# Moving the last quarter of the adaptive-modulation products (the FFN gate) from the input projection into the output projection, with removal of the log print

A Trainium2 kernel in Tile, reviewed for correctness before it was run.

## The reference

~~~python
import jax
import jax.numpy as jnp
from jax import lax
import numpy as np
D_MODEL = 2048
BATCH = 1
SEQ = 512
DEPTH = 1
GRID_W = 64
CTX_LEN = 256
EPS = 1e-6
NEG_INF = -1e30
CONV_CH = D_MODEL // 4
CONV_K = 31
NA_HEADS = 16
NA_HD = D_MODEL // 32
NA_DIM = NA_HEADS * NA_HD
NA_KH_MAX = 8
NA_KW = 16
NA_QB = 16
NA_KB = 32
HG_HEADS = 4
HG_DK = D_MODEL // 16
HG_DV = HG_DK
HG_DIM = HG_HEADS * HG_DK
HG_CHUNK = 64
MIX_DIM = CONV_CH + NA_DIM + HG_DIM
OFF_NA = 2 * CONV_CH
OFF_HG = OFF_NA + 3 * NA_DIM
IN_DIM = OFF_HG + 5 * HG_DIM
N_GROUPS = 4
EXP_PER_GROUP = 8
N_EXPERTS = N_GROUPS * EXP_PER_GROUP
TOP_K = 2
D_EXPERT = D_MODEL // 4
MOE_BLOCK = 128
kernel_name = "hybrid_conv_natten_hgrn2_hmoe_dit"
def _rmsnorm(x, g):
    xf = x.astype(jnp.float32)
    y = xf * lax.rsqrt(jnp.mean(xf * xf, axis=-1, keepdims=True) + EPS)
    return (y * g.astype(jnp.float32)).astype(x.dtype)
def _layernorm(x, g, b):
    xf = x.astype(jnp.float32)
    mu = jnp.mean(xf, axis=-1, keepdims=True)
    var = jnp.mean(jnp.square(xf - mu), axis=-1, keepdims=True)
    y = (xf - mu) * lax.rsqrt(var + EPS) * g.astype(jnp.float32) + b.astype(jnp.float32)
    return y.astype(x.dtype)
def _conv_module(u, w_dw, b_dw, ln_g, ln_b):
    a, gate = jnp.split(u, 2, axis=-1)
    h = a * jax.nn.sigmoid(gate)
    h = lax.conv_general_dilated(
        h, w_dw[:, None, :].astype(h.dtype), window_strides=(1,),
        padding=[(CONV_K // 2, CONV_K // 2)],
        dimension_numbers=("NWC", "WIO", "NWC"), feature_group_count=CONV_CH)
    h = h + b_dw.astype(h.dtype)
    return jax.nn.silu(_layernorm(h, ln_g, ln_b))
def _na_col_tables():
    nb = GRID_W // NA_QB
    qcol = np.arange(GRID_W).reshape(nb, NA_QB)
    kstart = np.clip(np.arange(nb) * NA_QB - NA_KW // 2, 0, GRID_W - NA_KB)
    kcol = kstart[:, None] + np.arange(NA_KB)[None, :]
    wstart = np.clip(qcol - NA_KW // 2, 0, GRID_W - NA_KW)
    dcol = kcol[:, None, :] - qcol[:, :, None]
    ok = (kcol[:, None, :] >= wstart[:, :, None]) & (kcol[:, None, :] < wstart[:, :, None] + NA_KW)
    dcol_idx = np.clip(dcol + NA_KW - 1, 0, 2 * NA_KW - 2)
    return kcol, dcol_idx, ok
def _na_latent(q, k, v, kc, vc, rpb):
    B, T, H, hd = q.shape
    rows = T // GRID_W
    kh = min(NA_KH_MAX, rows)
    nb = GRID_W // NA_QB
    kcol, dcol_idx, ok = _na_col_tables()
    scale = hd ** -0.5
    col_bias = jnp.where(ok, rpb.astype(jnp.float32)[:, :, dcol_idx], NEG_INF)
    qg = jnp.moveaxis(q.reshape(B, rows, nb, NA_QB, H, hd), 1, 0)
    kg = k.reshape(B, rows, GRID_W, H, hd)
    vg = v.reshape(B, rows, GRID_W, H, hd)
    def row_block(args):
        r, q_r = args
        sr = jnp.clip(r - kh // 2, 0, rows - kh)
        k_b = lax.dynamic_slice_in_dim(kg, sr, kh, axis=1)[:, :, kcol]
        v_b = lax.dynamic_slice_in_dim(vg, sr, kh, axis=1)[:, :, kcol]
        drow = sr + jnp.arange(kh) - r
        bias = jnp.take(col_bias, drow + NA_KH_MAX - 1, axis=1).transpose(0, 2, 3, 1, 4)
        s_win = jnp.einsum("bjqhd,brjkhd->bhjqrk", q_r, k_b).astype(jnp.float32) * scale + bias[None]
        s_ctx = jnp.einsum("bjqhd,bchd->bhjqc", q_r, kc).astype(jnp.float32) * scale
        s = jnp.concatenate([s_win.reshape(B, H, nb, NA_QB, kh * NA_KB), s_ctx], axis=-1)
        p = jax.nn.softmax(s, axis=-1).astype(v.dtype)
        p_win = p[..., : kh * NA_KB].reshape(B, H, nb, NA_QB, kh, NA_KB)
        p_ctx = p[..., kh * NA_KB:]
        return (jnp.einsum("bhjqrk,brjkhd->bjqhd", p_win, v_b)
                + jnp.einsum("bhjqc,bchd->bjqhd", p_ctx, vc))
    o = lax.map(row_block, (jnp.arange(rows), qg))
    return jnp.moveaxis(o, 0, 1).reshape(B, T, H * hd)
def _ctx_attn(q, k, v):
    B, L, H, hd = q.shape
    s = jnp.einsum("bqhd,bkhd->bhqk", q, k).astype(jnp.float32) * hd ** -0.5
    p = jax.nn.softmax(s, axis=-1).astype(v.dtype)
    return jnp.einsum("bhqk,bkhd->bqhd", p, v).reshape(B, L, H * hd)
def _heads(a):
    B, T, _ = a.shape
    return a.astype(jnp.float32).reshape(B, T, HG_HEADS, -1).transpose(0, 2, 1, 3)
def _hgrn_gates(z, lb):
    logf = jnp.logaddexp(jnp.log(lb), jnp.log1p(-lb) + jax.nn.log_sigmoid(z))
    return logf, -jnp.expm1(logf)
def _hgrn_scan(q, k, v, logf, s0):
    B, H, T, DK = q.shape
    DV = v.shape[-1]
    n = T // HG_CHUNK
    def chunks(a):
        return a.reshape(B, H, n, HG_CHUNK, a.shape[-1]).transpose(2, 0, 1, 3, 4)
    tri = jnp.tril(jnp.ones((HG_CHUNK, HG_CHUNK), dtype=bool))[:, :, None]
    def step(S, inp):
        qc, kc, vc, lf = inp
        b = jnp.cumsum(lf, axis=2)
        diff = b[:, :, :, None, :] - b[:, :, None, :, :]
        decay = jnp.exp(jnp.where(tri, diff, -jnp.inf))
        att = jnp.einsum("bhtk,bhsk,bhtsk->bhts", qc, kc, decay)
        o = (jnp.einsum("bhts,bhsv->bhtv", att, vc)
             + jnp.einsum("bhtk,bhkv->bhtv", qc * jnp.exp(b), S))
        b_last = b[:, :, -1, :]
        S = (jnp.exp(b_last)[..., None] * S
             + jnp.einsum("bhsk,bhsv->bhkv", kc * jnp.exp(b_last[:, :, None, :] - b), vc))
        return S, o
    S, o = lax.scan(step, s0, (chunks(q), chunks(k), chunks(v), chunks(logf)))
    return o.transpose(1, 2, 0, 3, 4).reshape(B, H, T, DV), S
def _hgrn_readout(o, g, norm_g):
    B, H, T, DV = o.shape
    o = o * lax.rsqrt(jnp.mean(o * o, axis=-1, keepdims=True) + EPS)
    o = o.transpose(0, 2, 1, 3).reshape(B, T, H * DV) * norm_g.astype(jnp.float32)
    return (o * jax.nn.silu(g.astype(jnp.float32))).astype(g.dtype)
def _hgrn_branch(ul, uc, lb, norm_g, with_ctx):
    def prep(u):
        q, i, zf, zb, g = jnp.split(u, 5, axis=-1)
        return jax.nn.silu(_heads(q)), _heads(i), _heads(zf), _heads(zb), g
    ql, il, zfl, zbl, gl = prep(ul)
    qc, ic, zfc, zbc, gc = prep(uc)
    lb = lb.astype(jnp.float32)
    lb_f = lb[0].reshape(HG_HEADS, 1, HG_DK)
    lb_b = lb[1].reshape(HG_HEADS, 1, HG_DK)
    s0 = jnp.zeros((ul.shape[0], HG_HEADS, HG_DK, HG_DV), jnp.float32)
    def flip(a):
        return a[:, :, ::-1]
    lf, kf = _hgrn_gates(zfc, lb_f)
    oc_f, sc_f = _hgrn_scan(qc, kf, ic, lf, s0)
    lf, kf = _hgrn_gates(zfl, lb_f)
    ol_f, _ = _hgrn_scan(ql, kf, il, lf, sc_f)
    lbk, kb = _hgrn_gates(flip(zbc), lb_b)
    oc_b, sc_b = _hgrn_scan(flip(qc), kb, flip(ic), lbk, s0)
    lbk, kb = _hgrn_gates(flip(zbl), lb_b)
    ol_b, _ = _hgrn_scan(flip(ql), kb, flip(il), lbk, sc_b)
    out_l = _hgrn_readout(ol_f + flip(ol_b), gl, norm_g)
    out_c = _hgrn_readout(oc_f + flip(oc_b), gc, norm_g) if with_ctx else None
    return out_l, out_c
def _hier_moe(h, w_rg, b_rg, w_re, b_re, w1, w3, w2):
    N, D = h.shape
    pg = jax.nn.softmax((h @ w_rg).astype(jnp.float32) + b_rg.astype(jnp.float32), axis=-1)
    p_grp, grp = lax.top_k(pg, 1)
    le = ((h @ w_re).astype(jnp.float32) + b_re.astype(jnp.float32)).reshape(N, N_GROUPS, EXP_PER_GROUP)
    le = jnp.take_along_axis(le, grp[:, :, None], axis=1)[:, 0]
    p_exp, idx = lax.top_k(jax.nn.softmax(le, axis=-1), TOP_K)
    p_exp = p_exp / jnp.sum(p_exp, axis=-1, keepdims=True)
    eid = (grp * EXP_PER_GROUP + idx).reshape(-1).astype(jnp.int32)
    wt = (p_grp * p_exp).reshape(-1)
    A = N * TOP_K
    tok = jnp.arange(A, dtype=jnp.int32) // TOP_K
    nblk = -(-A // MOE_BLOCK) + N_EXPERTS
    P = nblk * MOE_BLOCK
    cnt = jax.ops.segment_sum(jnp.ones((A,), jnp.int32), eid, num_segments=N_EXPERTS)
    pcnt = (cnt + MOE_BLOCK - 1) // MOE_BLOCK * MOE_BLOCK
    pend = jnp.cumsum(pcnt)
    pstart = pend - pcnt
    start = jnp.cumsum(cnt) - cnt
    order = jnp.argsort(eid)
    se = eid[order]
    dst = pstart[se] + (jnp.arange(A, dtype=jnp.int32) - start[se])
    slot_tok = jnp.full((P,), N, jnp.int32).at[dst].set(tok[order])
    slot_w = jnp.zeros((P,), jnp.float32).at[dst].set(wt[order])
    blk_e = jnp.minimum(jnp.searchsorted(pend, jnp.arange(nblk, dtype=jnp.int32) * MOE_BLOCK, side="right"),
                        N_EXPERTS - 1)
    hpad = jnp.concatenate([h, jnp.zeros((1, D), h.dtype)], axis=0)
    xs = hpad[slot_tok].reshape(nblk, MOE_BLOCK, D)
    def expert_block(args):
        e, xb = args
        return (jax.nn.silu(xb @ w1[e]) * (xb @ w3[e])) @ w2[e]
    ys = lax.map(expert_block, (blk_e, xs)).reshape(P, D)
    ys = ys * slot_w.astype(ys.dtype)[:, None]
    return jax.ops.segment_sum(ys, slot_tok, num_segments=N + 1)[:N]
def setup_inputs(seed: int = 0) -> dict:
    key = jax.random.key(seed)
    ks = jax.random.split(key, 26)
    f32 = jnp.float32
    D = D_MODEL
    inv = D ** -0.5
    def nrm(k, shape, s):
        return jax.random.normal(k, shape, f32) * s
    return {
        "x": nrm(ks[0], (BATCH, SEQ, D), 1.0),
        "c": nrm(ks[1], (BATCH, D), 1.0),
        "ctx": nrm(ks[2], (BATCH, CTX_LEN, D), 1.0),
        "c_ctx": nrm(ks[3], (D,), 1.0),
        "w_ada": nrm(ks[4], (DEPTH, D, 6 * D), 0.5 * inv),
        "b_ada": nrm(ks[5], (DEPTH, 6 * D), 0.02),
        "g_mix": 1.0 + nrm(ks[6], (DEPTH, D), 0.02),
        "g_ffn": 1.0 + nrm(ks[7], (DEPTH, D), 0.02),
        "w_in": nrm(ks[8], (DEPTH, D, IN_DIM), inv),
        "conv_w": nrm(ks[9], (DEPTH, CONV_K, CONV_CH), CONV_K ** -0.5),
        "conv_b": nrm(ks[10], (DEPTH, CONV_CH), 0.02),
        "conv_ln_g": 1.0 + nrm(ks[11], (DEPTH, CONV_CH), 0.02),
        "conv_ln_b": nrm(ks[12], (DEPTH, CONV_CH), 0.02),
        "na_rpb": nrm(ks[13], (DEPTH, NA_HEADS, 2 * NA_KH_MAX - 1, 2 * NA_KW - 1), 0.1),
        "hgrn_lb": nrm(ks[14], (DEPTH, 2, HG_DIM), 0.5),
        "hgrn_norm_g": 1.0 + nrm(ks[15], (DEPTH, HG_DIM), 0.02),
        "w_out": nrm(ks[16], (DEPTH, MIX_DIM, D), MIX_DIM ** -0.5),
        "w_router_group": nrm(ks[17], (DEPTH, D, N_GROUPS), inv),
        "b_router_group": nrm(ks[18], (DEPTH, N_GROUPS), 0.01),
        "w_router_expert": nrm(ks[19], (DEPTH, D, N_EXPERTS), inv),
        "b_router_expert": nrm(ks[20], (DEPTH, N_EXPERTS), 0.01),
        "w_exp_gate": nrm(ks[21], (DEPTH, N_EXPERTS, D, D_EXPERT), inv),
        "w_exp_up": nrm(ks[22], (DEPTH, N_EXPERTS, D, D_EXPERT), inv),
        "w_exp_down": nrm(ks[23], (DEPTH, N_EXPERTS, D_EXPERT, D), D_EXPERT ** -0.5),
        "g_final": 1.0 + nrm(ks[24], (D,), 0.02),
    }
def reference(x, c, ctx, c_ctx, w_ada, b_ada, g_mix, g_ffn, w_in, conv_w, conv_b, conv_ln_g,
              conv_ln_b, na_rpb, hgrn_lb, hgrn_norm_g, w_out, w_router_group, b_router_group,
              w_router_expert, b_router_expert, w_exp_gate, w_exp_up, w_exp_down, g_final):
    B, T, D = x.shape
    L = ctx.shape[1]
    lbs = jnp.cumsum(jax.nn.softmax(hgrn_lb.astype(jnp.float32), axis=0), axis=0)
    lbs = lbs - lbs[:1]
    sc_lat = jax.nn.silu(c)
    sc_ctx = jax.nn.silu(c_ctx)
    xl, xc = x, ctx
    for l in range(DEPTH):
        with_ctx = l < DEPTH - 1
        mod_l = (sc_lat @ w_ada[l] + b_ada[l])[:, None, :]
        mod_c = (sc_ctx @ w_ada[l] + b_ada[l])[None, None, :]
        sh1_l, s1_l, ga1_l, sh2_l, s2_l, ga2_l = jnp.split(mod_l, 6, axis=-1)
        sh1_c, s1_c, ga1_c, sh2_c, s2_c, ga2_c = jnp.split(mod_c, 6, axis=-1)
        hl = _rmsnorm(xl, g_mix[l]) * (1.0 + s1_l) + sh1_l
        hc = _rmsnorm(xc, g_mix[l]) * (1.0 + s1_c) + sh1_c
        ul = hl @ w_in[l]
        uc = hc @ w_in[l]
        conv_l = _conv_module(ul[..., :OFF_NA], conv_w[l], conv_b[l], conv_ln_g[l], conv_ln_b[l])
        qa, ka, va = [a.reshape(B, T, NA_HEADS, NA_HD) for a in jnp.split(ul[..., OFF_NA:OFF_HG], 3, axis=-1)]
        qcx, kcx, vcx = [a.reshape(B, L, NA_HEADS, NA_HD) for a in jnp.split(uc[..., OFF_NA:OFF_HG], 3, axis=-1)]
        na_l = _na_latent(qa, ka, va, kcx, vcx, na_rpb[l])
        hg_l, hg_c = _hgrn_branch(ul[..., OFF_HG:], uc[..., OFF_HG:], lbs[l], hgrn_norm_g[l], with_ctx)
        xl = xl + ga1_l * (jnp.concatenate([conv_l, na_l, hg_l], axis=-1) @ w_out[l])
        if with_ctx:
            conv_c = _conv_module(uc[..., :OFF_NA], conv_w[l], conv_b[l], conv_ln_g[l], conv_ln_b[l])
            na_c = _ctx_attn(qcx, kcx, vcx)
            xc = xc + ga1_c * (jnp.concatenate([conv_c, na_c, hg_c], axis=-1) @ w_out[l])
        hl = (_rmsnorm(xl, g_ffn[l]) * (1.0 + s2_l) + sh2_l).reshape(B * T, D)
        if with_ctx:
            hc = (_rmsnorm(xc, g_ffn[l]) * (1.0 + s2_c) + sh2_c).reshape(B * L, D)
            tokens = jnp.concatenate([hl, hc], axis=0)
        else:
            tokens = hl
        f = _hier_moe(tokens, w_router_group[l], b_router_group[l], w_router_expert[l],
                      b_router_expert[l], w_exp_gate[l], w_exp_up[l], w_exp_down[l])
        xl = xl + ga2_l * f[: B * T].reshape(B, T, D)
        if with_ctx:
            xc = xc + ga2_c * f[B * T:].reshape(B, L, D)
    return _rmsnorm(xl, g_final)
_drawn_inputs = setup_inputs
def setup_inputs(seed=0):
    import zlib
    import numpy as np
    out = dict(_drawn_inputs(seed))
    spreads = {}
    factors = {'ctx': 2.679,
     'b_ada': 2.992,
     'g_mix': 8.0,
     'g_ffn': 4.912,
     'conv_b': 33.758,
     'conv_ln_g': 24.355,
     'conv_ln_b': 23.146,
     'na_rpb': 8.0,
     'hgrn_norm_g': 8.0,
     'b_router_group': 7.736,
     'b_router_expert': 8.0,
     'g_final': 8.318}
    for name, (base, spread) in spreads.items():
        noise = np.random.default_rng([zlib.crc32(name.encode()), seed]).standard_normal(out[name].shape)
        drawn = base * np.exp(spread * noise) if base else spread * noise
        out[name] = jnp.asarray(drawn.astype(out[name].dtype))
    for name, factor in factors.items():
        out[name] = (out[name] * factor).astype(out[name].dtype)
    return out
~~~

## The kernel before

This version passed the check below.

Parts that the change does not touch are left out, as marked.

~~~python
from collections import deque
from contextlib import ExitStack
import concourse.bass as bass
import concourse.tile as tile
from concourse import mybir
from concourse._compat import with_exitstack
F32 = mybir.dt.float32
F32R = mybir.dt.float32r
BF16 = mybir.dt.bfloat16
U8 = mybir.dt.uint8
AF = mybir.ActivationFunctionType
ALU = mybir.AluOpType
AX = mybir.AxisListType
PSUM = bass.MemoryType.PSUM
P = 128
D = 2048
KT = D // P
T = 512
L = 256
S = T + L
ROWS = 8
CK = 31
HC = 4
NHEAD = 16
NE = 32
NL = 4 + NE
CAP = 64
EPS = 1e-6
RUN = 265
NSTART = 6
LEAD = 2
SUMS = (3, 6, 9)
TICK, TICK2, SPLIT, OP, MOST = 2.75, 4.15, 0.85, 0.95, 3
LOG=1
STEP, LEVEL, ATTN = 0.3, 3.0, -0.7
JOB = {"gate": 0.7, "zf": 1.4, "zb": 1.4, "k": 2.2, "q": 1.4}
NW = 6
SPLITS = {0: (4,), 1: (5,), 2: (6, 7), 4: (8,), 5: (9,), 6: (10, 11), 8: (12,), 9: (13,), 10: (14,), 11: (15,)}
STEPS = (0, 3, 3, 2, 2, 1, 1, 1, 1, 1, 1, 0, 0)
FIRST = (6, 4, 4, 2)
BOTH = ("k", "v", "zf", "zb", "i")
HEAD = ("zf", "zb", "i", "hq", "g")
MIX_ORDER = [0, 1, 2, 3, 12, 13, 14, 15, 4, 5, 6, 7, 8, 9, 10, 11]
@with_exitstack
def hybrid_block_kernel(ctx: ExitStack, tc: tile.TileContext, I, out):
    nc = tc.nc
    s_order = ctx.enter_context(ExitStack())
    s_order.enter_context(tc.manual_schedule())
    const = ctx.enter_context(tc.tile_pool(name="const", bufs=1))
    psum = ctx.enter_context(tc.tile_pool(name="psum", bufs=4, space=PSUM))
    def mmbank(name):
        return psum.tile([P, 512], F32, name=name, tag="mm")
    def bank(name):
        return psum.tile([P, 512], F32, name=name, tag="bg")
    s_work, s_x = (ctx.enter_context(ExitStack()) for _ in range(2))
    slab = ctx.enter_context(tc.tile_pool(name="slab", bufs=1))
    work = s_work.enter_context(tc.tile_pool(name="work", bufs=1))
    xpool = s_x.enter_context(tc.tile_pool(name="xpool", bufs=1, side="right"))
    vec = work.tile([P, I["vec"].shape[1]], F32, name="vec")
    nc.sync.dma_start(vec, I["vec"])
    cf = const.tile([P, 256], F32, name="cf")
    nc.sync.dma_start(cf, I["cf"])
    onesc = work.tile([P, P], F32, name="onesc")
# ... lines 64 to 77 left out
    sc = work.tile([P, KT, 2], F32, name="sc")
    nc.scalar.activation(sc, c_in, AF.Silu)
    mods = const.tile([P, 6, KT, 2], F32, name="mods")
    warm = const.tile([P, 1], F32, name="warm")
# ... lines 82 to 88 left out
    def t2(name, dtype=F32, shape=None):
        return work.tile(shape or [P, 512], dtype, name=name, tag="t2", bufs=27)
    def t1(name, dtype=F32, shape=None):
        return work.tile(shape or [P, 256], dtype, name=name, tag="t1", bufs=7)
    def raw(name, shape=None):
        return slab.tile(shape or [P, 512], F32, name=name, tag="raw", bufs=6)
    def small(name, w=1):
        return work.tile([P, w], F32, name=name, tag=f"s{w}", bufs=8)
    def split_tiles(n):
        return [slab.tile([P, n], F32R, name=name, tag=name, bufs=2) for name in ("wh", "wl")]
# ... lines 99 to 107 left out
    cs = work.tile([P, KT, 32], F32, name="cs", tag="bias", bufs=2)
# ... lines 109 to 112 left out
    for k in range(KT):
        x_t = t2(f"x{k}")
        nc.sync.dma_start(x_t, I["xT"][k])
        xs.append(x_t)
    seq = deque()
    for k in range(KT):
        for q in range(8):
            seq.append(("ada", k, q))
            if q == 3 and k:
                seq.append(("st", k - 1, 1))
            if q == 7:
# ... lines 124 to 126 left out
    def head_load():
# ... lines 128 to 131 left out
        else:
            if q in (1, 5):
                w = raw("w_ada")
            elif q in (0, 2, 4):
                w = work.tile([P, 512], F32, name="w_ada", tag="kx", bufs=4)
# ... lines 137 to 140 left out
    def head_get(*key):
        while seq and (len(here) < 12 or key not in here):
            head_load()
        return here.pop(key)
# ... lines 145 to 151 left out
    xh = xpool.tile([P, KT, S], F32R, name="xh")
    xl = xpool.tile([P, KT, S], F32R, name="xl")
    def head_mm(k, q, acc):
        w = head_get("ada", k, q)
        for i in range(2):
            kt = 2 * q + i
            g = kt % 4
            nc.tensor.matmul(acc[32 * g:32 * g + 32, 0:256], cs[:, kt, :], w[:, 256 * i:256 * i + 256],
                             start=kt < 4, stop=kt >= KT - 4, tile_position=(0, 32 * g))
    def head_mods(k, a_s):
        pm = bank("pm")
# ... lines 163 to 177 left out
    ps0 = {}
    prods, wst = deque(), {}
    def start_product(k, u):
        if k == 0:
# ... lines 182 to 184 left out
        product(ps0[u], wh[:, sl], wl[:, sl], xh[:, k, 0:T], xl[:, k, 0:T], k == 0, k == KT - 1)
    def run(q, n):
        for _ in range(min(n, len(q))):
            q.popleft()()
    ss = bank("ss")
# ... lines 190 to 197 left out
    for k in range(KT + 2):
        if k < KT:
            acc = bank("acc")
        for q in range(8):
            if k < KT:
                head_mm(k, q, acc)
            if 1 <= k <= KT and q in (0, 4):
                wst[k - 1, q // 4] = split(head_get("st", k - 1, q // 4)[:, 0:384], 384)
            if q == 1 and 1 <= k <= KT:
                head_mods(k - 1, a_s)
                modulated(k - 1)
            run(prods, 1)
            if 1 <= k <= KT and q in (3, 7):
                half = q // 4
                prods += [lambda u=u, k=k: start_product(k - 1, u) for u in range(3 * half, 3 * half + 3)]
        if k < KT:
            a_s = t1("a_s")
            nc.scalar.copy(a_s, acc[:, 0:256])
        if k < KT:
            nc.vector.tensor_mul(xs[k], xs[k], rstd)
    run(prods, len(prods))
    def context():
        acc = None
        for j, x_t in enumerate(xcs):
            sq = t2("sq", shape=[P, 2, L])
            nc.scalar.activation(sq, x_t, AF.Square)
            if j:
# ... lines 225 to 232 left out
        for j in range(2):
            nc.tensor.matmul(ssc[:, 0:L], ones, acc[:, j], start=j == 0, stop=j == 1)
        v, r = t1("v1"), t1("r1")
        nc.vector.tensor_scalar(v, ssc[:, 0:L], 1.0 / D, EPS, op0=ALU.mult, op1=ALU.add)
        yield 0.3
# ... lines 238 to 241 left out
        yield 1.0
        rows = r[:, None, :].to_broadcast([P, 2, L])
        for j in range(LEAD + 8):
            if j < 8:
                nc.gpsimd.tensor_tensor(xcs[j], xcs[j], rows, op=ALU.mult)
            j -= LEAD
            if j < 0:
                continue
            for i in range(2):
                k, x_t = 2 * j + i, xcs[j][:, i]
                nc.scalar.activation(x_t, x_t, AF.Identity, bias=mods[:, 1, k, 1:2], scale=mods[:, 0, k, 1:2])
            h, l = (t[:, 2 * j:2 * j + 2, T:S] for t in (xh, xl))
            nc.scalar.copy(h, xcs[j])
            nc.gpsimd.tensor_tensor(l, xcs[j], h.bitcast(F32), op=ALU.subtract)
            yield 0.0
    cmask = work.tile([P, 3, 256], BF16, name="cmask")
    lmask = work.tile([P, 8, P], U8, name="lmask")
    for v in range(3):
        m = t1("cm")
        nc.sync.dma_start(m, I["cmask"][:, v])
        nc.gpsimd.tensor_copy(cmask[:, v], m)
    for v in range(0, 8, 4):
        m = t2("lm", shape=[P, 4, P])
        nc.sync.dma_start(m, I["lmask"][:, v:v + 4])
        nc.gpsimd.tensor_copy(lmask[:, v:v + 4], m)
    mix = {}
    taps = deque()
    stages = deque()
    mod_ops = deque()
    def step(n=1):
        cost, rest = 0.0, []
        for _ in range(n):
            while stages:
                try:
                    y = next(stages[0])
                    cost += y if isinstance(y, float) else LEVEL if callable(y) else STEP
                    if callable(y):
                        rest.append(y)
                    break
                except StopIteration:
                    stages.popleft()
        return cost, rest
    def rest_of_mods():
        loads = deque()
        def load(j, kt):
            w = raw("w_ada2")
            nc.sync.dma_start(w, I["w_ada2"][j, :, kt])
            loads.append(w)
        seq = [(j, kt) for j in range(16) for kt in range(KT)]
        ahead = iter(seq)
        accs = {}
        def one(j, kt):
            nxt = next(ahead, None)
            if nxt:
                load(*nxt)
            if kt == 0:
                accs[j] = t2("m_acc")
                nc.vector.tensor_scalar(accs[j], loads.popleft(), sc[:, kt, 0:1], None, op0=ALU.mult)
            else:
                nc.vector.scalar_tensor_tensor(accs[j], loads.popleft(), sc[:, kt, 0:1], accs[j],
                                               op0=ALU.mult, op1=ALU.add)
        def total(j):
            a = accs.pop(j)
            sums = bank("sums")
            for i in range(4):
                nc.tensor.matmul(sums[32 * i:32 * i + 32, 0:128], ones[:, 0:32], a[:, cc(i)], start=True, stop=True,
                                 tile_position=(0, 32 * i))
            rows = t1("rows", shape=[P, 128])
            nc.scalar.copy(rows, sums[:, 0:128])
            yield
            pm = bank("pm")
            nc.tensor.matmul(pm[:, 0:4], rows, strips, start=True, stop=True)
            yield
            which, k0 = j // 4, 4 * (j % 4)
            m = mods[:, 2 + which, k0:k0 + 4, 0]
            nc.vector.tensor_tensor(m, pm[:, 0:4], b_ada[:, 32 + 16 * which + k0:36 + 16 * which + k0], op=ALU.add)
            if which == 2:
                nc.vector.tensor_scalar(m, m, 1.0, None, op0=ALU.add)
                nc.vector.tensor_mul(m, m, g_ffn[:, k0:k0 + 4])
        def first():
            load(*next(ahead))
            load(*next(ahead))
        mod_ops.append(first)
        sums = None
        for j, kt in seq:
            mod_ops.append(lambda j=j, kt=kt: one(j, kt))
            if j and kt in SUMS:
                mod_ops.append(sums)
            if kt == KT - 1:
                sums = lambda g=total(j): next(g, None)
        mod_ops.extend([sums] * 3)
    def conv_in(j, pa_, pg):
        hp = t2("hp")
        nc.scalar.activation(hp, pg, AF.Sigmoid)
        nc.vector.tensor_mul(hp, pa_, hp)
        mix[j] = t2(f"mix{j}")
        def tap(k):
            d = k - CK // 2
            if d == 0:
                nc.vector.tensor_scalar(mix[j], hp, conv_w[:, j, k:k + 1], conv_b[:, j:j + 1], op0=ALU.mult, op1=ALU.add)
                return
            o, i = slice(max(0, -d), T - max(0, d)), slice(max(0, d), T - max(0, -d))
            nc.vector.scalar_tensor_tensor(mix[j][:, o], hp[:, i], conv_w[:, j, k:k + 1], mix[j][:, o],
                                           op0=ALU.mult, op1=ALU.add)
        for k in [CK // 2] + [k for k in range(CK) if k != CK // 2]:
            taps.append(lambda k=k: tap(k))
    def conv_norm(calm):
        tot = t2("ctot")
        for j in range(3):
            nc.gpsimd.tensor_tensor(tot, mix[j + 1], tot if j else mix[0], op=ALU.add)
        yield
        yield
        mu = bank("mu")
        nc.tensor.matmul(mu, onesc, tot, start=True, stop=True)
        yield
# ... lines 357 to 388 left out
    def gate_of(pz, pzc):
        f, fc, k, kc = t2("f"), t1("fc"), t2("k"), t1("kc")
        nc.scalar.activation(f, pz, AF.Sigmoid)
        nc.scalar.activation(k, pz, AF.Sigmoid, scale=-1.0)
# ... lines 393 to 395 left out
    def context_key(d, fc, kc):
        w = t1("wc")
        a, b = (w[:, L - 2::-1], fc[:, L - 1:0:-1]) if d == 0 else (w[:, 1:L], fc[:, 0:L - 1])
        e = L - 1 if d == 0 else 0
# ... lines 400 to 406 left out
    def copy_in(ps):
        v, vc = t2("iv"), t1("ivc")
        nc.scalar.copy(v, ps[0])
        nc.scalar.copy(vc, ps[1][:, 0:L])
# ... lines 411 to 415 left out
    def hgrn(h, z, vals, q, g):
# ... lines 417 to 421 left out
        A = t2("A")
# ... lines 423 to 425 left out
        def level(l):
            m = 1 << l
            v4 = lambda t: t.rearrange("p (b two m) -> p b two m", two=2, m=m)
            shp = [P, T // (2 * m), m]
            kk, qq = X[l] = t2("kk"), t2("qq")
# ... lines 431 to 476 left out
        yield level(0)
        v, vc = t2("vtok"), t1("vtokc")
        nc.scalar.copy(v, b0)
        nc.scalar.copy(vc, b1[:, 0:L])
# ... lines 481 to 495 left out
        level_take(6)
        order = ((0, 1, 2, 3), (3, 2, 1, 0))
        bt = [bank("kt0"), bank("kt1"), bank("ktc")]
        ktl = [t2("ktl0"), t2("ktl1"), t2("ktlc")]
        for d in range(2):
            for c in order[d][:3]:
                nc.tensor.transpose(bt[d][:, cc(c)], kh[d][:, cc(c)], ident)
            for c in range(2):
# ... lines 504 to 516 left out
        S_ = []
        for d in range(2):
            S_.append(work.tile([P, P], F32, name="S0", tag="st", bufs=4))
# ... lines 520 to 522 left out
        for n in range(4):
            if n < 3:
                ps = bank("ps")
                for d in range(2):
                    c = order[d][n]
                    nc.tensor.matmul(ps[:, cc(d)], ktl[d][:, cc(c)], v[:, cc(c)], start=True, stop=True)
            for d in range(2):
                c = order[d][n]
                nc.tensor.matmul(o[:, cc(c)], S_[d], qp[d][:, cc(c)], start=n == 0 and d == 0, stop=False)
            if n < 3:
                for d in range(2):
                    c = order[d][n]
                    s1 = work.tile([P, P], F32, name="S1", tag="st", bufs=4)
                    i = 128 * c + end(d, 128)
# ... lines 537 to 563 left out
    def bias_of(h):
        run_ = t1("run", shape=[P, RUN])
        src = I["rpb"]
        for uu in range(2):
            nc.sync.dma_start(run_[64 * uu:64 * uu + 64],
                              bass.AP(tensor=src.tensor, offset=src.offset + h * src.shape[1] + 8 * uu,
                                      ap=[[31, 8], [1, 8], [1, RUN]]))
        B = work.tile([P, 4, 256], F32, name="bias", tag="bias", bufs=2)
# ... lines 572 to 579 left out
    HALF = (slice(0, 64), slice(64, 128))
    def keys_in(ps):
        kx = [work.tile([P, S], F32R, name="kx", tag="kx", bufs=4) for _ in range(2)]
        kl, klc = t2("kl", F32R), t1("klc", F32R)
        for h, hs in enumerate(HALF):
            nc.scalar.copy(units(kx[h][hs, 0:T]), by_unit(ps[0][hs]))
# ... lines 586 to 592 left out
    def values_in(ps):
        t, c = t2("vT"), t1("vC")
        nc.scalar.copy(units(t), by_unit(ps[0]))
        nc.scalar.copy(c, ps[1][:, 0:L])
# ... lines 597 to 605 left out
    def attention(p, kx, vv, qq):
# ... lines 607 to 612 left out
        yield
        va_, vb_, vx = t2("va"), t2("vb"), t1("vx", shape=[P, 128])
        nc.vector.tensor_copy(va_, b[0])
        nc.scalar.copy(vb_, b[1])
# ... lines 617 to 623 left out
        U0 = (0, 1, 3, 4)
        sS, sums, ptS = {}, {}, {}
        for n in range(7):
            j = n - 3
# ... lines 628 to 636 left out
            if 0 <= j < 4:
                for h in range(2):
                    rs = small("rs")
                    nc.vector.reciprocal(rs, sums[j, h])
                    nc.scalar.mul(sS[j, h], sS[j, h], rs)
            if n < 4:
                for h, hs in enumerate(HALF):
# ... lines 644 to 654 left out
                    nc.scalar.activation(s_, s_, AF.Exp, bias=nm, scale=-1.0, accum_out=sm)
                    sums[n, h] = sm
            j = n - 2
            if 0 <= j < 4:
# ... lines 659 to 670 left out
        yield
    order = unit_order()
    jobs = deque()
    got = {}
    count = {"conv": 0, "h": 0, "p": 0}
    def finish(n, ps):
# ... lines 677 to 689 left out
        elif n == "v":
            got["qq"] = {}
            stages.append(attention(count["p"], got["k"], values_in(ps), got["qq"]))
            count["p"] += 1
        elif n == "q":
            got["qq"]["q"] = queries_in(ps)
        if all(m in got for m in HEAD):
            zf, zb, i, q, g = (got.pop(m) for m in HEAD)
            stages.append(hgrn(count["h"], (zf, zb), i, q, g))
            count["h"] += 1
    ticks = deque()
    def add_tick(load, mm, scale=None):
        ticks.append((load, mm, scale))
    state = {}
    def in_unit(u):
        n = order[u][0]
        both = n in BOTH
        for q in range(KT // 4):
            def load(w, q=q):
                nc.sync.dma_start(w, I["w_in"][u - NSTART, :, 4 * q:4 * q + 4])
            def mm(wh, wl, q=q):
                if q == 0:
                    state["ps"] = (mmbank("p0"), mmbank("p1") if both else None)
                p0, p1 = state["ps"]
                for i in range(4):
                    kt = 4 * q + i
                    product(p0, wh[:, cc(i)], wl[:, cc(i)], xh[:, kt, 0:T], xl[:, kt, 0:T], kt == 0, kt == KT - 1)
                    if both:
                        product(p1[:, 0:L], wh[:, cc(i)], wl[:, cc(i)], xh[:, kt, T:S], xl[:, kt, T:S],
                                kt == 0, kt == KT - 1)
                if q == KT // 4 - 1:
                    ps = state["ps"]
                    jobs.append(lambda: finish(n, ps))
            add_tick(load, mm, 0.125 if n == "q" else None)
    for u in range(NSTART, 52):
        in_unit(u)
    n_in = len(ticks)
    mh, ml, halves = {}, {}, {}
    ob, pl = {}, {}
    TWO = (slice(0, NL), slice(64, 64 + NL))
    waiting = deque()
    def out_tile(dt, po):
        xt = ob["xt"].pop(dt)
# ... lines 733 to 741 left out
        waiting.append((dt, xt))
        while waiting and (dt % 2 or dt == KT - 2):
            k, x_ = waiting.popleft()
            sl = TWO[k % 2]
            nc.tensor.matmul(pl["log"][sl], ob["wrs"][:, k], x_, start=k < 2, stop=k >= KT - 2,
                             tile_position=(0, sl.start))
        if dt == KT - 1:
            rows = pt.rearrange("p (t d) -> p t d", t=4)
            sqs = [ob["pool"].tile([P, P], F32, name="sq", tag="sq", bufs=4) for _ in range(4)]
            for t in (0, 1):
                nc.scalar.activation(sqs[t], pt[:, cc(t)], AF.Square, accum_out=ob["ssq"][:, t, dt:dt + 1])
            nc.vector.tensor_copy(xr[:, 2:4, cc(dt)], rows[:, 2:4])
            for t in (2, 3):
                x_ = xr[:, t, cc(dt)]
                nc.vector.tensor_tensor_reduce(sqs[t], x_, x_, 1.0, 0.0, op0=ALU.mult, op1=ALU.add,
                                               accum_out=ob["ssq"][:, t, dt:dt + 1])
            nc.scalar.copy(ob["logs"][0][TWO[1]], pl["log"][TWO[1]])
            nc.scalar.copy(xr[:, 0:2, cc(dt)], rows[:, 0:2])
            return
        nc.scalar.copy(xr[:, :, cc(dt)], pt.rearrange("p (t d) -> p t d", t=4))
        for t in range(4):
            sq = ob["pool"].tile([P, P], F32, name="sq", tag="sq", bufs=4)
# ... lines 764 to 768 left out
    for dts in [range(4)] + [range(dt, dt + 1) for dt in range(4, KT - 4)] + [range(KT - 4, KT)]:
        for q in range(4):
            for dt in dts:
                def load(w, dt=dt, q=q):
                    nc.sync.dma_start(w, I["w_out"][dt, :, 4 * q:4 * q + 4])
                def mm(wh, wl, dt=dt, q=q):
# ... lines 775 to 777 left out
                    for i in range(4):
                        m = MIX_ORDER[4 * q + i]
                        product(po, wh[:, cc(i)], wl[:, cc(i)], mh[m], ml[m], q == 0 and i == 0, q == 3 and i == 3)
                    if q == 3:
                        jobs.append(lambda: stages.append(out_tile(dt, po)))
                add_tick(load, mm)
    loaded, parts = deque(), deque()
    pending = deque()
    def refill(n):
        while len(loaded) < n and pending:
            w = raw("w")
            pending.popleft()(w)
            loaded.append(w)
    def tick(beside):
# ... lines 792 to 796 left out
        if loaded:
            nxt = loaded.popleft()
            later = lambda: parts.append(split(nxt, scale=ticks[0][2]))
        else:
            later = lambda: None
        wh, wl = parts.popleft()
        later()
        n = len(jobs)
        mm(wh, wl)
        beside(n)
# ... lines 807 to 811 left out
    for k in range(0, KT, 2):
        xcs.append(t2(f"xc{k}", shape=[P, 2, L]))
        nc.sync.dma_start(xcs[-1], I["cT"][:, k:k + 2])
    for u in range(NSTART):
        finish(order[u][0], (ps0[u], None))
    rest_of_mods()
    normed, calm = [None], [False]
    ctx_steps = context()
    room = [0.0]
    def beside_in(i, n):
        run(jobs, n)
        cost, rest = step(1)
        cost += next(ctx_steps, 0.0)
        if n:
            cost += JOB.get(order[NSTART + (i - 1) // 4][0], 0.0)
        room[0] = min(room[0], 0.0) + (TICK2 if order[NSTART + i // 4][0] in BOTH else TICK) - SPLIT - cost
        ops = max(0, int(room[0] / OP + 0.5))
        if i >= n_in - 8:
            ops = max(ops, -(-len(mod_ops) // (n_in - i)))
        if taps:
            m = ops // 2
            run(taps, ops - m)
        else:
            m = ops = min(ops, MOST)
        run(mod_ops, m)
        room[0] -= OP * ops
        if LOG:
            print(i, order[NSTART + i // 4][0], ops, m, len(taps), len(mod_ops), round(room[0], 1), len(stages))
        for f in rest:
            f()
        if not taps and normed[0] is None and count["conv"] == 4 and i > 20:
            normed[0] = conv_norm(lambda: calm[0])
        elif normed[0] and i % 2 == 0:
            calm[0] = order[NSTART + i // 4][0] == "q" and i % 4 == 2
            next(normed[0], None)
    for i in range(n_in):
        tick(lambda n: beside_in(i, n))
    s_x.close()
    xres = ctx.enter_context(tc.tile_pool(name="xres", bufs=1, side="right"))
    xr = xres.tile([P, 4, D], F32, name="xr", tag="x")
    mixs = ctx.enter_context(tc.tile_pool(name="mixs", bufs=1, side="right"))
    ga1, B2, A2, ga2 = (mods[:, i, :, 0] for i in (2, 3, 4, 5))
    def four(which, name, dtype=F32):
        return mixs.tile([P, 4, 512], dtype, name=name, tag=f"m{which}")
    def split_mix(*at):
        for n in at:
            q, m = n // 4, MIX_ORDER[n]
            if n % 4 == 0:
                halves[q] = [four(2 * q + j, "mx", F32R) for j in range(2)]
            mh[m], ml[m] = (t[:, n % 4] for t in halves[q])
            nc.scalar.copy(mh[m], mix[m])
            (nc.gpsimd if 4 <= n < 15 else nc.vector).tensor_tensor(ml[m], mix[m], mh[m].bitcast(F32), op=ALU.subtract)
    def open_out():
        s_work.close()
        kp = ob["keep"] = ctx.enter_context(tc.tile_pool(name="keep", bufs=1))
        iota = ob["iota"] = kp.tile([P, 516], F32, name="iota")
        nc.sync.dma_start(iota, I["iota"])
        ob["ga2b"] = kp.tile([P, D], F32, name="ga2b")
        ob["g_fin"] = kp.tile([P, KT], F32, name="g_fin")
        nc.sync.dma_start(ob["g_fin"], I["g_fin"])
        ob["s_w"] = ctx.enter_context(ExitStack())
        ob["wpool"] = ob["s_w"].enter_context(tc.tile_pool(name="wpool", bufs=NW))
        ob["s_ob"] = ctx.enter_context(ExitStack())
        p = ob["pool"] = ob["s_ob"].enter_context(tc.tile_pool(name="ob", bufs=1))
        ob["tri"] = p.tile([P, 2, P], BF16, name="tri")
        nc.gpsimd.memset(ob["tri"][:, 1], 1.0)
        ob["ssq"] = p.tile([P, 4, KT], F32, name="ssq")
        cl = ob["cl"] = p.tile([P, NL], F32, name="cl")
        ob["xt"] = {}
        wr = p.tile([P, KT, NL], F32, name="wr")
        nc.sync.dma_start(wr, I["w_r"])
        tri = p.tile([P, P], F32, name="tri32")
        nc.sync.dma_start(tri, I["tri"])
        nc.gpsimd.tensor_copy(ob["tri"][:, 0], tri)
        ob["rev"] = p.tile([P, NL], F32, name="rev")
        nc.sync.dma_start(ob["rev"], I["rev"])
        br = p.tile([P, NL], F32, name="br")
        nc.sync.dma_start(br, I["b_r"].to_broadcast([P, NL]))
        wrs = ob["wrs"] = p.tile([P, KT, NL], F32, name="wrs")
        nc.gpsimd.tensor_tensor(wrs, wr, A2[:, :, None].to_broadcast([P, KT, NL]), op=ALU.mult)
        nc.gpsimd.tensor_tensor(wr, wr, B2[:, :, None].to_broadcast([P, KT, NL]), op=ALU.mult)
        def constant():
            ws = p.tile([P, NL], F32, name="ws")
# ... lines 895 to 901 left out
    def load_xt(dt):
        xt = ob["xt"][dt] = ob["pool"].tile([P, T], F32, name="xt", tag="xt", bufs=6)
        nc.sync.dma_start(xt, I["xT"][dt])
    def rows(t, k, n):
        return t[:, 0:2 * k * n // 512].rearrange("p a (b n) -> p (a b) n", n=n).rearrange("p (e k) n -> p e k n", e=2)
    wseq = deque()
    def add(name, e, k, nk, o, n):
        v = I[name][e:e + 2].rearrange("e (k p) n -> p e k n", p=P)
        wseq.append((nk, n, v[:, :, k:k + nk, o:o + n]))
    for e in range(0, NE, 2):
# ... lines 912 to 914 left out
        for c in range(4):
# ... lines 916 to 918 left out
            else:
                add("w2", e, 0, 4, 512 * c, 256)
                for k in (0, 2):
                    add("w2", e, k, 2, 512 * c + 256, 256)
    total = len(wseq)
    wtiles, used = deque(), []
    places = deque(["w"] * NW + list(range(8)))
    until = {p: total for p in range(8)}
    until[0] = 24 + 8
    for c in range(4):
        until[1 + c] = 20 + 2 * c
    def load_weights(n=1000):
        while places and wseq and n:
            n -= 1
            at = places.popleft()
            if at not in until or total - len(wseq) < until[at]:
                nk, c, v = wseq.popleft()
                if at == "w":
                    w = ob["wpool"].tile([P, 4, 512], F32, name="w", tag="w")
                elif at == "m":
                    w = moe.tile([P, 4, 512], F32, name="wm", tag="wm")
                else:
                    w = four(at, "w")
                w = rows(w, nk, c)
                for j in range(2):
                    nc.sync.dma_start(w[:, j], v[:, j])
                wtiles.append((w, at))
    def next_w():
        places.extend(used)
        used.clear()
        load_weights()
        w, at = wtiles.popleft()
        used.append(at)
        return w
    def beside_out(i, n):
        run(jobs, n)
        if i < 12:
            step(1)
            run(mod_ops, len(mod_ops))
            if i == 11:
                step(1000)
            split_mix(*SPLITS.get(i, ()))
            if i == 11:
                open_out()
        else:
            if i == 12:
                for dt in range(4):
                    load_xt(dt)
            if i >= 16 and i % 4 == 0:
                load_xt(i // 4)
            if i in (14, 15):
                next(ob["constant"])
            else:
                step(1)
            if i >= 16 and i % 4 == 2 and i < 16 + 4 * NW:
                load_weights(1)
            if i > 48 and i % 4 == 0:
                load_weights(2)
            if i == n_out - 2:
                table(AF.Sqrt)
                logs = ob["pool"].tile([P, T], F32, name="logs", tag="xt", bufs=6)
                adder = ob["pool"].tile([P, NL], F32, name="adder")
                nc.gpsimd.memset(logs, 0.0)
                nc.gpsimd.tensor_tensor(adder, ident[:, TWO[0]], ident[:, TWO[1]], op=ALU.add)
                ob["logs"] = logs, adder
    while taps:
        run(taps, 1)
    split_mix(*range(4))
    n_out = len(ticks)
    for i in range(n_out):
        tick(lambda n: beside_out(i, n))
    run(jobs, len(jobs))
    step(1000)
    keep, rt, iota, ga2b = ob["keep"], ob["pool"], ob["iota"], ob["ga2b"]
    def tiny(name, shape, dtype=F32, pool=None):
        return (pool or rt).tile([P] + shape, dtype, name=name)
    def rsqrt4(sums, new):
        v, r = new("q_v"), new("q_r")
        nc.vector.tensor_scalar(v, sums, 1.0 / D, EPS, op0=ALU.mult, op1=ALU.add)
        nc.scalar.activation(r, v, AF.Sqrt)
        nc.vector.reciprocal(r, r)
        return v, r
    def token_parts(n, engine=nc.vector):
# ... lines 1002 to 1007 left out
        else:
            h, l = (slab.tile([P, 512], F32R, name="part", tag="raw", bufs=6) for _ in range(2))
# ... lines 1010 to 1016 left out
    rst = keep.tile([P, 4], F32, name="rst")
    s4 = tiny("s4", [4])
    nc.vector.tensor_reduce(s4, ob["ssq"], axis=AX.X, op=ALU.add)
    rsqrt_newton(rst, *rsqrt4(s4, lambda n: tiny(n, [4])))
    table(AF.Exp)
    held = [mmbank("held") for _ in range(4)]
# ... lines 1023 to 1055 left out
    nc.vector.tensor_reduce(gm, w[:, :, 0:4], axis=AX.X, op=ALU.max)
    oh1, gh = tiny("oh1", [4, NE], pool=keep), tiny("gh", [4, 4], pool=keep)
    nc.vector.tensor_tensor(by_group(oh1), by_group(w[:, :, 4:]), over(wm), op=ALU.is_equal)
    nc.vector.tensor_tensor(gh, w[:, :, 0:4], bc(gm, 4), op=ALU.is_equal)
# ... lines 1060 to 1062 left out
    nc.vector.tensor_reduce(m2, by_group(rem), axis=AX.X, op=ALU.max)
    eg = tiny("eg", [4, 4], pool=keep)
    nc.scalar.activation(eg, lg[:, :, 0:4], AF.Exp)
    e2 = tiny("e2", [4, 4], pool=keep)
    nc.scalar.activation(e2, m2, AF.Exp)
    gate_rows(10, KT)
    for q in range(2):
        nc.scalar.copy(ga2b[:, 512 * q:512 * q + 512], held[q])
    oh2 = tiny("oh2", [4, NE], pool=keep)
    nc.vector.tensor_tensor(by_group(oh2), by_group(rem), over(m2), op=ALU.is_equal)
    nc.vector.tensor_tensor(oh2, oh2, rev[:, :, 4:], op=ALU.mult)
# ... lines 1074 to 1083 left out
    place = keep.tile([P, 4, NE], F32, name="place")
    nc.vector.scalar_tensor_tensor(place, pp[:, 0:4 * NE].rearrange("p (t e) -> p t e", t=4), 1.0, take,
                                   op0=ALU.add, op1=ALU.mult)
    aux = keep.tile([P, 4, 1 + NE], F32, name="aux")
    def weights():
        gs, den = tiny("gs", [4], pool=keep), tiny("den", [4, 4], pool=keep)
        nc.vector.tensor_reduce(gs, eg, axis=AX.X, op=ALU.add)
        nc.vector.tensor_scalar(den, e2, 1.0, None, op0=ALU.add)
# ... lines 1092 to 1100 left out
    moe = s_moe.enter_context(tc.tile_pool(name="moe", bufs=1))
    places.append("m")
    turn = deque([held[0], held[1]])
    def prod():
        turn.rotate()
        return turn[0]
    def gather(g):
        oh = moe.tile([P, 4, 4, CAP], F32R, name="oh", tag="oh", bufs=1)
# ... lines 1109 to 1113 left out
        if g == 1:
            ob["parts"] = four(0, "parts", F32R)
        parts_ = deque(first_parts if g == 0 else [token_parts(0), token_parts(1)])
        yield oh, hs
        pgs = held[2:]
        for n in range(16):
            c, t = n // 4, n % 4
            if t == 0:
                if g == 0:
                    pgs = [bank("pg"), bank("pg")]
                pg = [pgs[i // 2][:, 256 * (i % 2):256 * (i % 2) + 256] for i in range(4)]
            if g == 0 and n < 13:
                parts_.append(token_parts(n + 3))
            now = parts_.popleft()
            for i in range(4):
                for m, y in enumerate(now):
                    nc.tensor.matmul(pg[i], y[:, cc(i)], oh[:, t], start=t == 0 and m == 0 and i % 2 == 0,
                                     stop=t == 3 and m == 1 and i % 2 == 1)
            if g and n < 14:
                parts_.append(token_parts(n + 2))
            if n == 3:
# ... lines 1135 to 1138 left out
                norm = moe.tile([P, 256], F32, name="norm", tag="norm", bufs=1)
                nc.scalar.copy(norm, pr[:, 0:256])
            if t == 3:
                for i in range(4):
                    k = 4 * c + i
                    h = moe.tile([P, 256], F32, name="hg", tag="hg", bufs=16)
# ... lines 1145 to 1148 left out
    xf = {}
    late = deque()
    fs = keep.tile([P, 4, 5], F32, name="fs")
    def square(t, i, x):
        nc.scalar.activation(raw("fsq")[:, 0:x.shape[1]], x, AF.Square, accum_out=fs[:, t, i:i + 1])
    def gather_next(g):
        nonlocal coming, slots
# ... lines 1156 to 1174 left out
    def expert_pair(e, oh, hs):
        last = e == NE - 2
        ahead = e % 4 == 2 and not last
        sl = 64 * (e % 4)
        gu = []
        for name in ("w1", "w3"):
            acc = prod()
            for c in range(4):
                if name == "w1" and e == 0:
                    steps(FIRST[c])
                for k in range(4 * c, 4 * c + 4):
# ... lines 1186 to 1190 left out
                while late:
                    late.popleft()()
                if name == "w1" and e and e % 4 == 0:
                    steps(STEPS[10 + c] if c < 3 else 0)
                if name == "w3" and ahead:
                    steps(STEPS[1 + c])
            gu.append(acc)
            if name == "w1":
# ... lines 1199 to 1206 left out
                tw = moe.tile([P, 2], F32, name="tw", tag="tw", bufs=2)
# ... lines 1208 to 1212 left out
                oht = slab.tile([P, T], F32R, name="oht", tag="raw", bufs=6)
# ... lines 1214 to 1220 left out
        at = slab.tile([P, 512], F32, name="at", tag="raw", bufs=6)
        nc.scalar.copy(at, pt)
        def down(c, o, n):
            pd = prod()
            w, nk = None, 0
            for f in range(4):
                if w is None or f - f0 == w.shape[2]:
                    w, f0 = next_w(), f
                for j in range(2):
# ... lines 1230 to 1266 left out
    any_i = keep.tile([1, 1], mybir.dt.int32, name="any_i")
    def overflow():
        far = raw("far", [P, 4, NE])
        nc.vector.tensor_scalar(far, place, float(CAP), None, op0=ALU.is_gt)
        any_p = keep.tile([P, 1], F32, name="any_p")
# ... lines 1272 to 1275 left out
        any_f = keep.tile([1, 1], F32, name="any_f")
# ... lines 1277 to 1291 left out
    fin = keep.tile([P, 4, 4], F32, name="fin")
# ... lines 1293 to 1300 left out
    ov = s_ov.enter_context(tc.tile_pool(name="ov", bufs=1))
    def big(shape, name):
        return ov.tile([P] + shape, F32, name=name, tag="big", bufs=2)
    with tc.If(flag > 0):
        far = ov.tile([P, 4, NE], F32, name="far")
        nc.vector.tensor_scalar(far, place, float(CAP), None, op0=ALU.is_gt)
        nc.vector.tensor_tensor(far, far, aux[:, :, 1:], op=ALU.mult)
        hT = ov.tile([P, KT, T], F32, name="hT")
# ... lines 1309 to 1315 left out
        ce = ov.tile([P, 1], F32, name="ce")
        nc.vector.memset(ce, 0.0)
        with tc.For_i(0, NE, 1) as e:
            here_ = ov.tile([P, NE], F32, name="here")
            nc.vector.tensor_scalar(here_, iota[:, 0:NE], ce, None, op0=ALU.is_equal)
            nc.vector.tensor_scalar(ce, ce, 1.0, None, op0=ALU.add)
            pick = ov.tile([P, 4, NE], F32, name="pick")
            nc.vector.tensor_tensor(pick, far, here_[:, None, :].to_broadcast([P, 4, NE]), op=ALU.mult)
            we = ov.tile([P, 4], F32, name="we")
# ... lines 1325 to 1364 left out
    last = ctx.enter_context(tc.tile_pool(name="last", bufs=4))
    for t in range(4):
        o_ = last.tile([P, D], F32, name="o", tag="o")
# ... lines 1368 to 1373 left out
def constants():
# ... lines 1375 to 1399 left out
    rev = np.tile(np.concatenate([np.arange(4, 0, -1), np.tile(np.arange(8, 0, -1), 4)]), (P, 1)).astype(np.float32)
# ... lines 1401 to 1440 left out
_INS = ["x", "c", "ctx", "c_ctx", "w_ada", "b_ada", "g_mix", "g_ffn", "w_in", "conv_w", "conv_b", "conv_ln_g",
        "conv_ln_b", "na_rpb", "hgrn_lb", "hgrn_norm_g", "w_out", "w_router_group", "b_router_group",
        "w_router_expert", "b_router_expert", "w_exp_gate", "w_exp_up", "w_exp_down", "g_final"]
_OUTS = [((1, T, D), "float32")]
def kernel(**inputs):
# ... lines 1446 to 1453 left out
    aps = {n: nc.dram_tensor(n, a.shape, _mybir.dt.from_np(a.dtype), kind="ExternalInput").ap()
           for n, a in arrays.items()}
    shape, dtype = _OUTS[0]
    o = nc.dram_tensor("out_0_dram", shape, _mybir.dt.from_np(_np.dtype(dtype)), kind="ExternalOutput").ap()
# ... lines 1458 to 1462 left out
~~~

## The change

The 16 column groups of the second adaptive-modulation matrix are split in two. Groups 0 to 11 still run beside the input projection. Groups 12 to 15, which only feed the final FFN gate `ga2`, go into a new queue `late_ops` that drains beside the output projection, where VectorE has more room. Their accumulator and row buffers come from the output-phase pool, and the debug print is removed.

~~~diff
--- before.py
+++ after.py
@@ -30,9 +30,8 @@
 NSTART = 6
 LEAD = 2
 SUMS = (3, 6, 9)
 TICK, TICK2, SPLIT, OP, MOST = 2.75, 4.15, 0.85, 0.95, 3
-LOG=1
 STEP, LEVEL, ATTN = 0.3, 3.0, -0.7
 JOB = {"gate": 0.7, "zf": 1.4, "zb": 1.4, "k": 2.2, "q": 1.4}
 NW = 6
 SPLITS = {0: (4,), 1: (5,), 2: (6, 7), 4: (8,), 5: (9,), 6: (10, 11), 8: (12,), 9: (13,), 10: (14,), 11: (15,)}
@@ -266,9 +265,9 @@
         nc.gpsimd.tensor_copy(lmask[:, v:v + 4], m)
     mix = {}
     taps = deque()
     stages = deque()
-    mod_ops = deque()
+    mod_ops, late_ops = deque(), deque()
     def step(n=1):
         cost, rest = 0.0, []
         for _ in range(n):
             while stages:
@@ -294,9 +293,9 @@
             nxt = next(ahead, None)
             if nxt:
                 load(*nxt)
             if kt == 0:
-                accs[j] = t2("m_acc")
+                accs[j] = t2("m_acc") if j < 12 else ob["pool"].tile([P, 512], F32, name="m_acc", tag="m_acc", bufs=2)
                 nc.vector.tensor_scalar(accs[j], loads.popleft(), sc[:, kt, 0:1], None, op0=ALU.mult)
             else:
                 nc.vector.scalar_tensor_tensor(accs[j], loads.popleft(), sc[:, kt, 0:1], accs[j],
                                                op0=ALU.mult, op1=ALU.add)
@@ -305,9 +304,9 @@
             sums = bank("sums")
             for i in range(4):
                 nc.tensor.matmul(sums[32 * i:32 * i + 32, 0:128], ones[:, 0:32], a[:, cc(i)], start=True, stop=True,
                                  tile_position=(0, 32 * i))
-            rows = t1("rows", shape=[P, 128])
+            rows = t1("rows", shape=[P, 128]) if j < 12 else ob["pool"].tile([P, 128], F32, name="rows", tag="rows")
             nc.scalar.copy(rows, sums[:, 0:128])
             yield
             pm = bank("pm")
             nc.tensor.matmul(pm[:, 0:4], rows, strips, start=True, stop=True)
@@ -323,14 +322,16 @@
             load(*next(ahead))
         mod_ops.append(first)
         sums = None
         for j, kt in seq:
-            mod_ops.append(lambda j=j, kt=kt: one(j, kt))
-            if j and kt in SUMS:
-                mod_ops.append(sums)
+            ops = mod_ops if j < 12 else late_ops
+            ops.append(lambda j=j, kt=kt: one(j, kt))
+            if j % 12 and kt in SUMS:
+                ops.append(sums)
             if kt == KT - 1:
                 sums = lambda g=total(j): next(g, None)
-        mod_ops.extend([sums] * 3)
+                if j in (11, 15):
+                    ops.extend([sums] * 3)
     def conv_in(j, pa_, pg):
         hp = t2("hp")
         nc.scalar.activation(hp, pg, AF.Sigmoid)
         nc.vector.tensor_mul(hp, pa_, hp)
@@ -834,10 +835,8 @@
         else:
             m = ops = min(ops, MOST)
         run(mod_ops, m)
         room[0] -= OP * ops
-        if LOG:
-            print(i, order[NSTART + i // 4][0], ops, m, len(taps), len(mod_ops), round(room[0], 1), len(stages))
         for f in rest:
             f()
         if not taps and normed[0] is None and count["conv"] == 4 and i > 20:
             normed[0] = conv_norm(lambda: calm[0])
@@ -965,8 +964,9 @@
                 for dt in range(4):
                     load_xt(dt)
             if i >= 16 and i % 4 == 0:
                 load_xt(i // 4)
+            run(late_ops, 1 if i % 3 == 0 else 2)
             if i in (14, 15):
                 next(ob["constant"])
             else:
                 step(1)
~~~

## The check

The check is the build for the chip, then a run in the instruction-level simulator with its race detector on. The run must end, and the outputs must be finite and agree with the reference within bounds. The ways it can end:

A. it passes
B. a data race: two accesses to the same memory (SBUF, PSUM or DRAM) that nothing orders, a PSUM bank conflict among them
C. a semaphore race: a wait that different increments can meet, or an increment or clear that is not ordered with a wait and can change what the wait sees
D. deadlock or hang: instructions wait on each other for ever, whether the build finds the cycle, the simulator stops, or the run times out
E. NaN or inf turns up in an output or on the way
F. wrong values: finite, but they differ from the reference by more than the check allows
G. a read of memory that was never written or still holds another tile's data, or an access out of bounds
H. the build refuses the kernel: no space, an operand or instruction that the hardware rules do not allow, or a check of the builder such as low-precision accumulation
I. the chip stops the program with an error

## The review, before the run

**Queue counts.** `late_ops` holds 64 products. It also holds three `sums` steps in each of groups 13, 14 and 15, and three more at the end, which makes 76. It is drained by `run(late_ops, 1 if i % 3 == 0 else 2)` in the branch for i ≥ 12. The output phase has 16 × 4 = 64 ticks, so 52 remain. Of these, 18 have i % 3 == 0, giving 18 + 2·34 = 86 calls. The queue empties before `gate_rows` reads `ga2`.

`j % 12` skips groups 0 and 12, and `j in (11, 15)` closes each half. Every `total` generator therefore gets its three `next` calls, and group 11 finishes in `mod_ops`. Safe.

**Accumulators.** `m_acc` has two buffers. Group j is reduced at `kt` 3 of group j+1, before group j+2 starts. `rows` has one buffer and one user at a time. Safe.

**PSUM.** `sums` and `pm` are short-lived tiles of the four-buffer `bg` tag. They sit beside the long-lived `pl["log"]` and the transposes of `out_tile`. Fewer than four should be held at once.

**The `raw` ring.** `ahead` is shared, so the last early products already load (12,0) and (12,1). Both tiles stay in `raw` (six slots) from the end of the input phase until tick 12, while `refill` keeps taking slots for `w_out`. If the look-ahead fits the other four slots, this works. If `refill` goes deeper once `mod_ops` is empty, the loads wait on a release that comes later. The relevant lines of `tick` are not shown, so this stays open.

**Operands of the late products (least trust).** `one` reads `sc[:, kt, 0:1]`. The declaration is `sc = work.tile([P, KT, 2], F32, name="sc")`. At i == 11 `open_out` runs `s_work.close()`, and the pools `keep`, `wpool` and `ob` are opened in the space that `work` gave back. The first late product runs at i == 12, so all 64 of them read a tile whose pool is closed.

The change moves `m_acc` and `rows` to `ob["pool"]` for exactly this reason, but leaves `sc` where it was. `b_ada`, read in `total`, is probably a view of `vec`, which is also a `work` tile. `strips` may be another. In the earlier version every such read came before the close.

**What the late read leads to.** A tile's release depends on all its accessors, so the release of `sc` must follow `one(15, 15)`. Space for `iota`, `tri32`, `wr` and `m_acc` depends on the release of `work`. The late product itself writes `m_acc` in `ob["pool"]`. The chain is therefore: `m_acc` needs space from `work`; `work` needs `sc` released; `sc` needs the product that writes `m_acc`.

`manual_schedule` suggests that program order is kept. The `iota` DMA of `open_out` would then also stand on the sync queue ahead of most of the `w_ada2` loads that the late reads need. The builder should find no progress possible.

If the builder instead frees `work` at the close, the alternatives are a refusal of the access at build, or a read of bytes owned by another tile. It could survive only if reuse were tracked per address, `sc` fell under the late-written `ga2b`, and `b_ada` were not overwritten.

**Space.** `ob` grows by 2·2 KiB + 0.5 KiB. A rough sum is `mixs` 64, `wpool` 48, `xres` 32, `slab` 20, `ob` about 21 to 25, `keep` about 10 to 13 and `const` about 2. That comes to about 197 to 204 KiB before the addition. The SBUF page of the Trainium skill gives about 208 KiB usable, so a space refusal is possible too.

**Numerics.** The arithmetic and its order per group are unchanged, and `mods[:, 5]` is written before its reader. Removing `LOG` has no effect on the program.

Chances: A 7%, B 4%, C 1%, D 42%, E 2%, F 7%, G 15%, H 21%, I 1%.

Forecast: D

## The result

The version deadlocked.

~~~text
DeadlockException: Deadlock detected!
  line 1458, in kernel: with _tile.TileContext(nc) as tc:
~~~

## The repair

A later version passed the same check. Against the failing version:

~~~diff
--- before.py
+++ after.py
@@ -257,18 +257,22 @@
     lmask = work.tile([P, 8, P], U8, name="lmask")
     for v in range(3):
         m = t1("cm")
         nc.sync.dma_start(m, I["cmask"][:, v])
         nc.gpsimd.tensor_copy(cmask[:, v], m)
     for v in range(0, 8, 4):
         m = t2("lm", shape=[P, 4, P])
         nc.sync.dma_start(m, I["lmask"][:, v:v + 4])
         nc.gpsimd.tensor_copy(lmask[:, v:v + 4], m)
+    lastc = const.tile([P, KT + KT + 4], F32, name="lastc")
+    nc.gpsimd.tensor_copy(lastc[:, 0:KT], sc[:, :, 0])
+    nc.gpsimd.tensor_copy(lastc[:, KT:2 * KT], b_ada[:, 80:96])
+    nc.gpsimd.tensor_copy(lastc[:, 2 * KT:], strips)
     mix = {}
     taps = deque()
     stages = deque()
     mod_ops, late_ops = deque(), deque()
     def step(n=1):
         cost, rest = 0.0, []
         for _ in range(n):
             while stages:
                 try:
@@ -287,39 +291,41 @@
             nc.sync.dma_start(w, I["w_ada2"][j, :, kt])
             loads.append(w)
         seq = [(j, kt) for j in range(16) for kt in range(KT)]
         ahead = iter(seq)
         accs = {}
         def one(j, kt):
             nxt = next(ahead, None)
             if nxt:
                 load(*nxt)
+            s = sc[:, kt, 0:1] if j < 12 else lastc[:, kt:kt + 1]
             if kt == 0:
                 accs[j] = t2("m_acc") if j < 12 else ob["pool"].tile([P, 512], F32, name="m_acc", tag="m_acc", bufs=2)
-                nc.vector.tensor_scalar(accs[j], loads.popleft(), sc[:, kt, 0:1], None, op0=ALU.mult)
+                nc.vector.tensor_scalar(accs[j], loads.popleft(), s, None, op0=ALU.mult)
             else:
-                nc.vector.scalar_tensor_tensor(accs[j], loads.popleft(), sc[:, kt, 0:1], accs[j],
+                nc.vector.scalar_tensor_tensor(accs[j], loads.popleft(), s, accs[j],
                                                op0=ALU.mult, op1=ALU.add)
         def total(j):
             a = accs.pop(j)
             sums = bank("sums")
             for i in range(4):
                 nc.tensor.matmul(sums[32 * i:32 * i + 32, 0:128], ones[:, 0:32], a[:, cc(i)], start=True, stop=True,
                                  tile_position=(0, 32 * i))
             rows = t1("rows", shape=[P, 128]) if j < 12 else ob["pool"].tile([P, 128], F32, name="rows", tag="rows")
             nc.scalar.copy(rows, sums[:, 0:128])
             yield
             pm = bank("pm")
-            nc.tensor.matmul(pm[:, 0:4], rows, strips, start=True, stop=True)
+            nc.tensor.matmul(pm[:, 0:4], rows, strips if j < 12 else lastc[:, 2 * KT:], start=True, stop=True)
             yield
             which, k0 = j // 4, 4 * (j % 4)
             m = mods[:, 2 + which, k0:k0 + 4, 0]
-            nc.vector.tensor_tensor(m, pm[:, 0:4], b_ada[:, 32 + 16 * which + k0:36 + 16 * which + k0], op=ALU.add)
+            b = b_ada[:, 32 + 16 * which + k0:36 + 16 * which + k0] if j < 12 else lastc[:, KT + k0:KT + k0 + 4]
+            nc.vector.tensor_tensor(m, pm[:, 0:4], b, op=ALU.add)
             if which == 2:
                 nc.vector.tensor_scalar(m, m, 1.0, None, op0=ALU.add)
                 nc.vector.tensor_mul(m, m, g_ffn[:, k0:k0 + 4])
         def first():
             load(*next(ahead))
             load(*next(ahead))
         mod_ops.append(first)
         sums = None
         for j, kt in seq:
~~~

## Which parts matter

Each of these was run through the same check:

- only the part of the repair at lines 266 to 266 (from `mix = {}`) of the failing version: deadlocked, as before
- the repair without its part at lines 296 to 300 (from `if kt == 0:`) of the failing version: deadlocked, as before
- the repair without its part at lines 312 to 312 (from `nc.tensor.matmul(pm[:, 0:4], rows, strips, start=True, stop=True)`) of the failing version: deadlocked, as before
- the repair without its part at lines 316 to 316 (from `nc.vector.tensor_tensor(m, pm[:, 0:4], b_ada[:, 32 + 16 * which + k0:3`) of the failing version: deadlocked, as before

## Why

**The fault.** The late products read tiles of a pool that is already closed, and whose space other tiles are to take. `sc` is declared as `sc = work.tile([P, KT, 2], F32, name="sc")`. At output tick 11, `beside_out` calls `open_out`. That function runs `s_work.close()` and opens `keep`, `wpool` and `ob`. The new line `run(late_ops, 1 if i % 3 == 0 else 2)` stands in the branch for i ≥ 12, so every product of groups 12 to 15 is issued after the close.

Each of these products has `sc[:, kt, 0:1]` as its scalar. `total` then reads `strips` in the `pm` matmul and `b_ada` in the final add.

**Code order.**
- First, at tick 11, come the new pools and their first writes, such as `nc.sync.dma_start(iota, I["iota"])`. These are the waiters, because a tile placed in the old `work` space needs the earlier tiles there released.
- Later, from tick 12 on, come the readers of `sc`, `strips` and `b_ada`. These are the holders, because a tile is released only after all its accessors.

The queue holds 64 products and 12 `sums` steps, 76 entries. From tick 12 it drains five per three ticks, so 75 are gone after tick 56 and the last runs at tick 57. The waiter at tick 11 therefore waits for instructions that come after it.

**The cycle.** The holders cannot run first. Their own accumulator is `ob["pool"].tile([P, 512], F32, name="m_acc", tag="m_acc", bufs=2)`, and `rows` is in `ob["pool"]` too. Most of their `w_ada2` loads stand behind the `iota` DMA on the sync queue. `s_order.enter_context(tc.manual_schedule())` suggests that written order is kept. Tile finds the cycle while leaving `with _tile.TileContext(nc) as tc:` and raises `Deadlock detected!`.

In the earlier version `run(mod_ops, len(mod_ops))` had emptied the whole queue before `open_out` at tick 11, so no such read followed the close.

**The repair.** It adds `lastc` in `const`, which stays open, and fills it early:
- `sc[:, :, 0]` goes into columns 0 to 15.
- `b_ada[:, 80:96]` goes into columns 16 to 31. These are the columns that `32 + 16 * which + k0` reaches for `which` = 3.
- `strips` goes into the last four columns.

For j ≥ 12 the three reads then go to `lastc`, so none of them touches `work`. The declaration of `ones`, which `total` also reads, is left out; that it lies outside `work` is inferred from the pass. This cures the fault: the readers of the closed space now all precede the close.

**What the runs decide.** Adding `lastc` and its copies without switching any read still deadlocked. Leaving out the switch of the `sc` read, of the `strips` read or of the `b_ada` read each deadlocked as well. Any one of the three late reads is therefore enough, and all three switches together with the tile that feeds them are needed.

The move of `m_acc` and `rows` to `ob["pool"]`, the counts in `late_ops`, the `raw` look-ahead and the removal of `LOG` stay as they were in the passing version. They are not faults.

**Not settled.** The message names neither waiter nor holder, so which new tile stopped first is not known. It is also not shown whether the cycle closed through the space of `m_acc`, through the order of an engine's queue, or through both. The declarations of `b_ada` and `strips` are left out above. That they lie in `work`, perhaps as views of `vec`, is inferred from the runs.

## On a chip

The builder stops while scheduling, so no program exists that could reach the chip; this rests on the tool message. Whether the late-read bytes themselves would have been overwritten is not shown. If waits that form such a cycle were emitted, the engines would hang: the Trainium skill's page Debugging Trainium Hangs lists an unsatisfiable set of dependencies or waits as a kernel-level cause.

## The review in hindsight

The review forecast D and named the cause. The deciding step compared the tile's pool with the tick of its new readers: "The first late product runs at i == 12, so all 64 of them read a tile whose pool is closed." It then built the cycle through `m_acc` in `ob["pool"]` and the `iota` DMA on the sync queue.

It also listed `b_ada` ("probably") and `strips` ("may be another") as further holders; their declarations are left out. The partial runs confirm that either one alone keeps the deadlock.

Two side suspicions came to nothing. The `raw` look-ahead was left open, and "a space refusal is possible too" stood behind part of a 21% chance for H. The repaired version passes with the same look-ahead and the same `ob` tiles, plus 36 more columns in `const`. The exact link at which the schedule stops was asserted as a chain through `m_acc`; no run separates that from the queue order.

## What to carry to other kernels

When work is moved to a later phase, list every operand it reads as well as the tiles it writes, and compare each operand's pool with the point where that pool closes. Here the accumulator and row buffers were moved to the new pool, but three inputs stayed in the closed one, and any one of them was enough to deadlock the build. Before the close, copy small late-read constants into a pool that stays open past the last late read, and switch every late read: adding the copy without using it still deadlocked.
